# A change to a kernel

A Trainium2 kernel in raw Bass. Each change is traced through the code before it is run; then its result is given, and at the end why.

## The inputs

From the reference program:

~~~python
D_MODEL = 1024
BATCH = 1
SEQ = 256
DEPTH = 1
DEC_BATCH = 8
DEC_SEQ = 1
PAST_LEN = 1024
PAGE_SIZE = 128
CONV_WIDTH = D_MODEL // 4
CONV_K = 3
ATTN_HEAD_DIM = 64
ATTN_HEADS = (D_MODEL - CONV_WIDTH) // ATTN_HEAD_DIM
ATTN_WIDTH = ATTN_HEADS * ATTN_HEAD_DIM
D_MIX = CONV_WIDTH + ATTN_WIDTH
D_IN_PROJ = 3 * CONV_WIDTH + 3 * ATTN_WIDTH
DILATED_PATTERNS = ((128, 1), (512, 4), (2048, 16))
WINDOW_MAX = max(w for w, _ in DILATED_PATTERNS)
ATTN_SCALE = 1.0 / math.sqrt(ATTN_HEAD_DIM)
N_BUCKETS = 32
MAX_DISTANCE = WINDOW_MAX
MEM_TOKENS = 256
MEM_HEADS = 4
MEM_HEAD_DIM = D_MODEL // MEM_HEADS
MEM_WIDTH = MEM_HEADS * MEM_HEAD_DIM
MEM_SCALE = 1.0 / math.sqrt(MEM_HEAD_DIM)
N_EXPERTS = 32
TOP_K = 4
D_FF = D_MODEL
SWIGLU_LIMIT = 7.0
SWIGLU_ALPHA = 1.702
EXPERT_BLOCK = 128
LN_EPS = 1e-5
DEEPNORM_ALPHA = (2 * DEPTH) ** 0.25
DEEPNORM_BETA = (8 * DEPTH) ** -0.25
NEG_INF = -1e30
kernel_name = 'hymba_conv_dilated_attn_moe_decoder_step'
~~~

The reference program's inputs, by name, type and shape:

~~~text
x_prompt: float32 [1, 256, 1024]
x_sample: float32 [8, 1, 1024]
mem_prompt: float32 [1, 256, 1024]
cache_win_k: float32 [1, 8, 1024, 12, 64]
cache_win_v: float32 [1, 8, 1024, 12, 64]
state_conv: float32 [1, 8, 2, 256]
cache_mem_k: float32 [1, 8, 256, 4, 256]
cache_mem_v: float32 [1, 8, 256, 4, 256]
rel_bias_table: float32 [32, 12]
w_in: float32 [1, 1024, 3072]
w_conv: float32 [1, 3, 256]
w_out: float32 [1, 1024, 1024]
ln1_g: float32 [1, 1024]
ln1_b: float32 [1, 1024]
w_mem_q: float32 [1, 1024, 1024]
w_mem_k: float32 [1, 1024, 1024]
w_mem_v: float32 [1, 1024, 1024]
w_mem_o: float32 [1, 1024, 1024]
ln2_g: float32 [1, 1024]
ln2_b: float32 [1, 1024]
w_router: float32 [1, 1024, 32]
b_router: float32 [1, 32]
w_gate_up: float32 [1, 32, 1024, 2048]
b_gate_up: float32 [1, 32, 2048]
w_down: float32 [1, 32, 1024, 1024]
b_down: float32 [1, 32, 1024]
ln3_g: float32 [1, 1024]
ln3_b: float32 [1, 1024]
~~~

## The kernel

This version passes the check below. Parts that the changes do not touch are left out, as marked.

~~~python
import math
from contextlib import ExitStack
import numpy as np
import concourse.bass as bass
from concourse import mybir
F32 = mybir.dt.float32
BF16 = mybir.dt.bfloat16
F32R = mybir.dt.float32r
I32 = mybir.dt.int32
ALU = mybir.AluOpType
ACT = mybir.ActivationFunctionType
AX = mybir.AxisListType
P = 128
D = 1024
DC = D // P
NP_ = 256
NS = 8
T = NP_ + NS
TCH = [(0, P), (P, P), (2 * P, NS)]
CW = 256
H = 12
E = 64
AW = H * E
HP = H // 2
NPROJ = 3 * CW + 3 * AW
MH = 4
MT = 256
NX = 32
TOPK = 4
SLOTS = 64
EPS = 1e-5
ALPHA = 2 ** 0.25
PAST = 1024
PATTERNS = ((128, 1), (512, 4), (2048, 16))
# ... lines 35 to 41 stand in the diff
XSTART = 5
# ... lines 43 to 49 stand in the diff
    return sum(1 for w, s in PATTERNS if 0 <= d <= w and d % s == 0)
def bucket(d):
    half = 16
    if d < half:
# ... lines 54 to 84 left out
def stream():
    s = [("xp", 0)] + [("win", i) for i in range(4)] + [("mp", 0)] + [("win", i) for i in range(4, 12)]
    rows = lambda i: [("qb", i), ("wk", 2 * i), ("wk", 2 * i + 1)]
    s += rows(0) + [("wmv", 0)] + rows(1) + [("wmv", i) for i in range(1, 4)] + rows(2)
    s += [("wmk", i) for i in range(2)] + rows(3) + [("wmk", i) for i in range(2, 4)]
    s += [("wv", b) for b in range(NS)]
# ... lines 91 to 97 stand in the diff
NPRE = len(STREAM)
NATB = (4, 4, 6, 0, 2, 4, 6, 4)
KEYS_AT = (1, 2, 4, 5, 6, 7, 8, 10)
# ... lines 101 to 104 left out
def decoder_layer(nc, x_prompt, x_sample, mem_prompt, cache_win_k, cache_win_v, state_conv, cache_mem_k,
# ... lines 106 to 109 left out
    with ctx:
        def sem(name):
            return ctx.enter_context(nc.semaphore(name))
# ... lines 113 to 119 left out
        arena = ctx.enter_context(nc.sbuf_tensor("arena", [P, ARENA], F32))
# ... lines 121 to 125 left out
        ps = ctx.enter_context(nc.psum_tensor("ps", [P, 8, 512], F32))
        psf = ps[:, :, :].rearrange("p b n -> p (b n)")
# ... lines 128 to 149 left out
        ident = con("ident")
# ... lines 151 to 153 left out
        def tiny(n):
            a = cut[0]
            cut[0] += n
            assert cut[0] <= 700
            return small[:, a:a + n]
        a_xT = region(DC * T)
        xT = view(a_xT, DC, T)
        a_xh = region(3 * D)
        xh = view(a_xh, 3, D)
# ... lines 163 to 173 left out
        mixT = view(a_mix, DC, T)
        a_memT = region(DC * MT)
        memT = view(a_memT, DC, MT)
        memkT = view(a_memT, DC, MT)
        memk_nat = view(a_xh, 2, D)
# ... lines 179 to 208 left out
        gcol, bcol = ([par[:, 6 + DC * (2 * i + j):6 + DC * (2 * i + j) + DC] for i in range(2)] for j in range(2))
# ... lines 210 to 213 left out
        mv = tiny(6).rearrange("p (t n) -> p t n", t=3)
        rstd = tiny(6).rearrange("p (t n) -> p t n", t=3)
        tab = tiny(H)
        tab8 = tiny(NS * H)
        bsm = tiny(2 * H).rearrange("p (c h) -> p c h", c=2)
        brc = tiny(1)
        bself = tiny(1)
        warm = tiny(2)
# ... lines 222 to 227 stand in the diff
        one3 = tiny(NX)
        m0 = a_proj
        xTe = view(m0, DC, P)
# ... lines 231 to 283 left out
        s_half = sem("s_half")
        s_dn = sem("s_dn")
        s_dn_out = sem("s_dn_out")
# ... lines 287 to 291 left out
        s_nat_out = sem("s_nat_out")
        s_nat_act = sem("s_nat_act")
# ... lines 294 to 299 stand in the diff
        s_mr = sem("s_mr")
        s_alpha = sem("s_alpha")
# ... lines 302 to 312 left out
        s_av = sem("s_av")
        s_av_out = sem("s_av_out")
        s_kq = sem("s_kq")
        s_kr = sem("s_kr")
        s_mkT = sem("s_mkT")
        s_mkT_out = sem("s_mkT_out")
# ... lines 319 to 328 left out
        s_sat_out = sem("s_sat_out")
        s_selfw = sem("s_selfw")
        s_selfd = sem("s_selfd")
        s_ln = sem("s_ln")
        s_var = sem("s_var")
        s_sq = sem("s_sq")
        s_xh = sem("s_xh")
        s_lt = sem("s_lt")
        s_lt_out = sem("s_lt_out")
# ... lines 338 to 381 left out
        def arrived(eng, key):
            n = AT[key]
            if key[0] in ("qb", "mqb"):
                if key[0] == "qb":
                    eng.wait_ge(s_spread[key[1]], 16)
                else:
                    eng.wait_ge(s_mq[key[1]], 16)
                return
            eng.wait_ge(landed[n % RING], landed_at(n))
        def slot(key):
            return ring[:, AT[key] % RING, :]
        def quarters(key):
            return slot(key).rearrange("p (k n) -> p k n", k=4)
# ... lines 395 to 399 left out
        def reader_done(eng, n):
            what, i = STREAM[n]
            if what == "xp":
                eng.wait_ge(s_xT, DC)
            elif what == "mp":
# ... lines 405 to 410 stand in the diff
                else:
                    per = 2 if what in ("wmv", "wmk") else 4
                    eng.wait_ge(s_dn, TILE0[what] + per * (i // 2 + 1))
            elif what == "qb":
                eng.wait_ge(s_kq, 2 * i + 2)
            elif what == "wk":
                eng.wait_ge(s_kr, i + 1)
            elif what == "mqb":
                eng.wait_ge(s_kr2, KEYS_IN_TURN.index(2 * i + 1) + 1)
            elif what == "mk":
                eng.wait_ge(s_kr2, KEYS_IN_TURN.index(i) + 1)
            else:
                eng.wait_ge(s_sav, i // 4 + 1 + (2 if what == "mv" else 0))
# ... lines 424 to 433 left out
        def item_arrived(eng, r, m):
            base = 0 if m % ESLOTS < 4 else LBASE[(NPRE + m % ESLOTS - 4) % RING]
            eng.wait_ge(expert_landed(m), 48 * r + (16 * (m // ESLOTS) + 16 + base))
# ... lines 437 to 452 left out
        def _(sp):
# ... lines 454 to 463 left out
            for n, (what, i) in enumerate(STREAM):
# ... lines 465 to 472 left out
                elif what in GROUP0:
                    w = {"win": w_in, "wmk": w_mem_k, "wmv": w_mem_v, "wout": w_out, "wmq": w_mem_q,
                         "wmo": w_mem_o}[what][0]
                    r0, c0 = 512 * (i % 2), 512 * (i // 2)
# ... lines 477 to 553 left out
        def _(pool):
# ... lines 555 to 587 left out
            pool.dma_start(scratch_q, qs_nat[0:NS, 0:AW]).then_inc(s_qscr, 16)
            pool.wait_ge(s_qscr, 16)
# ... lines 590 to 609 left out
            pool.wait_ge(s_dn_out, 32)
            pool.dma_start(mrows(o_mv), memv).then_inc(s_mst, 16)
            pool.dma_start(mrows(o_mk), memk_nat).then_inc(s_mst, 16)
            pool.wait_ge(s_nat_out, 5)
            pool.dma_start(scratch_mq, qs_nat[0:NS, :]).then_inc(s_qscr, 16)
            pool.wait_ge(s_qscr, 32)
            for i in MEM_PAIRS:
# ... lines 617 to 623 stand in the diff
            pool.dma_start(yb[0:NX], b_down[0].rearrange("e (h n) -> e h n", h=2)).then_inc(s_first, 16)
            for t in range(2):
                pool.wait_ge(s_x2b, t + 1)
# ... lines 627 to 633 stand in the diff
        @block.scalar
        def _(act):
            def x_high(c):
                act.wait_ge(s_xT, c + 1)
                nc.scalar.copy(x_hi[c], ps[:, XBANK[c], 0:T]).then_inc(s_xhi, 1)
            def dense_out(n, dst, width, scale=1.0):
                act.wait_ge(s_dn, n + 1)
                nc.scalar.activation(dst, ps[:, n % 4, 0:width], ACT.Copy, scale=scale).then_inc(s_dn_out, 1)
# ... lines 642 to 653 left out
            def bias_part(i):
                n, half = (2 * NX, NX, 3 * NX)[i // 2], i % 2
# ... lines 656 to 684 left out
            def av_out(h):
                act.wait_ge(s_av, h + 1)
                r = E * (h % 2)
                nc.scalar.copy(mixT[r:r + E, 2 + h // 2, 0:NP_], ps[r:r + E, 7, 0:NP_]).then_inc(s_av_out, 1)
# ... lines 689 to 702 left out
            def sample_exp(k, n, own_score):
# ... lines 704 to 706 left out
                if own_score:
                    nc.scalar.activation(es[0:n, 256:257], ssm[0:n, 0:1], ACT.Exp,
                                         bias=ssm[0:n, 2:3]).then_inc(s_sex, 1)
            def sample_av_out(k, width):
                for g in range(2):
                    act.wait_ge(s_sav, 2 * k + g + 1)
# ... lines 713 to 735 stand in the diff
            sample_exp(0, NS * H, True)
            sample_av_out(0, AW)
            nc.scalar.activation(warm[:, 0:1], con("ones")[:, 0:1], ACT.Sqrt)
# ... lines 739 to 742 left out
            nc.scalar.copy(xh[:, 0, :], psf[:, 3072:4096]).then_inc(s_mqs_out, 1)
            for n in range(40, 48):
                dense_out(n, mqT[:, n - 40, 0:NP_], NP_, 1.0 / 16)
            for h in range(H, H + MH + 2):
# ... lines 747 to 750 left out
                if h >= H + 2:
                    act.wait_ge(s_av, h - 1)
                    j = h - 2 - H
                    nc.scalar.copy(mixT[:, 2 * j:2 * j + 2, 0:NP_],
                                   ps[:, 7, :].rearrange("p (c n) -> p c n", c=2)).then_inc(s_av_out, 1)
# ... lines 756 to 797 left out
        def _(dve):
            own = [0]
            def link(ins):
                own[0] += 1
                ins.then_inc(dve_own, 1)
                dve.wait_ge(dve_own, own[0])
# ... lines 804 to 833 left out
            def rows_out(k, dst, n, width):
                b = NATB[k]
                dve.wait_ge(s_nat, k + 1)
                nc.vector.tensor_copy(dst, psf[0:n, 512 * b:512 * b + width]).then_inc(s_nat_out, 1)
            def bias_rest(n, half, i):
                dve.wait_ge(s_bcut, i)
                cols = slice(D * half, D * half + D)
                nc.vector.tensor_tensor(bgu_f[0:n, cols], bgu_f[0:n, cols], bgu3[0:n, cols],
                                        ALU.subtract).then_inc(s_brest, 1)
# ... lines 843 to 848 left out
            for c in range(DC):
                dve.wait_ge(s_mT, c + 1)
                nc.vector.tensor_copy(memT[:, c, :], ps[:, 4 + c % 4, 0:MT]).then_inc(s_mT_out, 1)
# ... lines 852 to 855 left out
            low_parts(11, 12)
            link(nc.vector.tensor_tensor(one3[0:3 * NX, :], ident[0:3 * NX, 0:NX], ident[0:3 * NX, NX:2 * NX],
# ... lines 858 to 863 stand in the diff
            u = proj[:, GC0:GC0 + 2, :]
            link(nc.vector.tensor_tensor(u, u, proj[:, HH0:HH0 + 2, :], ALU.mult))
            low_parts(12, 13)
            nc.vector.tensor_copy(ur[:, :, 0:NS], u[:, :, NP_:T]).then_inc(s_conv, 1)
            nc.vector.tensor_copy(ur[:, :, NS:NS + 2], u[:, :, NP_ - 2:NP_]).then_inc(s_conv, 1)
# ... lines 869 to 884 left out
            def key_sums(kk, width, heads, b, n_products, done):
# ... lines 886 to 889 left out
                nc.vector.tensor_reduce(dst, src, AX.X, ALU.add).then_inc(done, 1)
# ... lines 891 to 901 left out
            nc.vector.tensor_copy(beforeb, con("before")).then_inc(s_low, 1)
# ... lines 903 to 910 left out
            def head_max(h):
# ... lines 912 to 917 left out
                for c, (a, z, w) in enumerate(((0, 128, 128), (128, 384, 0))):
                    nc.vector.tensor_tensor_reduce(lg[:, b, a:z], ps[:, 4 + b, a:z], bias_of(h)[:, w:256], 1.0, -3e38,
                                                   ALU.add, ALU.max, mx[:, b, c:c + 1]).then_inc(dve_own, 1)
                    own[0] += 1
                dve.wait_ge(dve_own, own[0])
                nc.vector.tensor_scalar(nm[:, b, :], mx[:, b, :], -1.0, None, ALU.mult).then_inc(s_nm, 1)
# ... lines 924 to 930 left out
            def key_scores(b):
                arrived(dve, ("mqb", b // 2))
                arrived(dve, ("mk", b))
                for c in range(2):
                    for h in range(MH):
                        k = halves(("mk", b))[:, c, MT * h:MT * h + MT]
                        q = slot(("mqb", b // 2))[:, (b % 2) * D + MT * h:(b % 2) * D + MT * h + MT]
                        to = (c * NS + b) * MH + h
                        ins = nc.vector.tensor_tensor_reduce(k, k, q, 1.0, 0.0, ALU.mult, ALU.add,
                                                             ssc[:, to:to + 1])
                ins.then_inc(s_kr2, 1)
            for step in range(H):
# ... lines 943 to 945 left out
                if step in KEYS_AT:
                    b = KEYS_AT.index(step)
# ... lines 948 to 956 stand in the diff
                    dve.wait_ge(s_selfw, 32)
                    link(nc.vector.tensor_tensor(sself[0:n, :], sself[0:n, :], bself[0:n, :], ALU.add))
                dve.wait_ge(s_sT, k + 1)
                link(nc.vector.tensor_reduce(ssm[0:n, 1:2], ps[0:n, 4, 0:256], AX.X, ALU.max))
                if k == 0:
                    link(nc.vector.tensor_copy(ssm[0:n, 0:1], sself[0:n, :]))
                    link(nc.vector.tensor_tensor(ssm[0:n, 1:2], ssm[0:n, 1:2], ssm[0:n, 0:1], ALU.max))
                nc.vector.tensor_scalar(ssm[0:n, 2:3], ssm[0:n, 1:2], -1.0, None, ALU.mult).then_inc(s_snm, 1)
                dve.wait_ge(s_sex, 2 if k == 0 else 3)
                if k == 0:
                    link(nc.vector.tensor_tensor(ssm[0:n, 3:4], ssm[0:n, 3:4], es[0:n, 256:257], ALU.add))
# ... lines 968 to 973 stand in the diff
                dve.wait_ge(s_spT, k + 1)
                if k == 0:
                    nc.vector.tensor_tensor(selfw[0:NS, 0:n], ps[0:NS, 6, 0:n], con("own")[0:NS, :],
                                            ALU.mult).then_inc(s_spT_out, 1)
                nc.vector.tensor_copy(pts[:, :, 0:n], ps[:, 5, 0:2 * n].rearrange("p (c n) -> p c n", c=2)).then_inc(
                    s_spT_out, 1)
            def sample_pick(k):
                for g in range(2):
                    dve.wait_ge(s_sat, 2 * k + g + 1)
                    base = 2048 + 1024 * g
                    c0 = NP_ + 4 * g
                    for c in range(HP if k == 0 else DC):
                        lanes = psf[:, base + P * c:base + P * c + P].rearrange("p (l h) -> p h l", l=4)
                        if k == 0:
                            for i in range(2):
                                r = E * i
                                nc.vector.tensor_copy(mixT[r:r + E, 2 + c, c0:c0 + 4],
# ... lines 991 to 1005 stand in the diff
                    if j == 0:
                        between()
                dve.wait_ge(dve_own, own[0])
                link(nc.vector.bn_aggr(mv[0:n, t, :], stats[0:n, t, :]))
# ... lines 1010 to 1016 stand in the diff
                                                   ALU.mult, ALU.mult).then_inc(s_mr, 1)
# ... lines 1018 to 1029 stand in the diff
                    n = TCH[t][1]
                    stats_of(2, i, t, LASTB[t])
                    if i:
                        nc.vector.scalar_tensor_tensor(
                            yo[0:n, t, :], psf[0:n, 512 * LASTB[t]:512 * LASTB[t] + D], mv[0:n, t, 0:1],
                            g3[0:n, 0, :], ALU.subtract, ALU.mult).then_inc(s_g3d, 1)
                    scale_of(2, i, t, i == 0)
                    if i:
# ... lines 1038 to 1054 stand in the diff
                s_nat_out, 1)
            for b in KEYS_IN_TURN[:KEYS_FIRST]:
                key_scores(b)
            def mem_head_max(h):
# ... lines 1059 to 1063 left out
                nc.vector.tensor_scalar(nm[:, b, :], mx[:, b, :], -1.0, None, ALU.mult).then_inc(s_nm, 1)
            mem_parts = ((0, 256), (256, 512))
            mem_head_max(H)
            for h in range(H, H + MH):
# ... lines 1068 to 1078 stand in the diff
                ins = nc.vector.memset(tl, 0.0)
                if tl is not yb:
                    own[0] += 1
# ... lines 1082 to 1085 left out
            nc.vector.tensor_scalar(lgTs[0:NX, :], ps[0:NX, 0, 0:T], brc[0:NX, :], None, ALU.add).then_inc(
# ... lines 1087 to 1103 left out
            for t in range(3):
                own[0] += 1
                nc.vector.tensor_tensor_scan(cum[:, t, :], con("ones")[:, 0:NX], eqm[:, t, :], left[:, t:t + 1],
                                             ALU.mult, ALU.add).then_inc(dve_own, 1)
# ... lines 1108 to 1212 left out
        def _(pe):
            mm = nc.tensor.matmul
            tp = nc.tensor.transpose
# ... lines 1216 to 1222 left out
            for c in range(DC):
# ... lines 1224 to 1229 left out
                tp(ps[:, b, NP_:T], xh[0:NS, 2, cols], ident[0:NS, 0:NS]).then_inc(s_xT, 1)
            def turn_memory():
# ... lines 1232 to 1234 left out
                for c in range(DC):
# ... lines 1236 to 1238 left out
                    tp(ps[:, 4 + c % 4, P:2 * P], m2_[:, 1, P * c:P * c + P], ident).then_inc(s_mT, 1)
            def small_turns():
# ... lines 1241 to 1249 left out
                for c in range(2):
                    tp(ps[:, 6, 16 * c:16 * c + 16], xh[0:2 * NS, 0, P * c:P * c + P], ident[0:2 * NS, 0:2 * NS])
                pe.wait_ge(s_par, 16 * 6)
                n_par = 6 + 4 * DC
                tp(ps[:, 6, 32:32 + n_par], par_rows[0:n_par, :], ident[0:n_par, 0:n_par]).then_inc(s_bt, 1)
# ... lines 1255 to 1261 stand in the diff
                n0 = TILE0[what] + count * (i // 2)
                for j in range(count):
                    n = n0 + j
                    if i % 2 == 0 and n >= 4:
                        pe.wait_ge(s_dn_out, n - 3)
                    out, lhs, rhs = tiles[j]
                    for k in range(4):
                        kk = 4 * (i % 2) + k
# ... lines 1270 to 1277 stand in the diff
                         lambda w, k, kk: x[:, kk, 0:width]) for j in range(4)]
            def token_rows(x):
# ... lines 1280 to 1282 left out
            def win_half(i):
                for p in (2 * i, 2 * i + 1):
                    pe.wait_ge(s_wlo, p + 1)
                    for j in range(4):
                        n = 4 * (i // 2) + j
                        if p % 4 == 0 and n >= 4:
                            pe.wait_ge(s_dn_out, n - 3)
# ... lines 1290 to 1296 left out
                        if p % 4 == 3:
                            ins.then_inc(s_dn, 1)
# ... lines 1299 to 1331 left out
            def scores(h):
# ... lines 1333 to 1338 left out
                mm(ps[:, b, P:3 * P], q[:, P:2 * P], k[:, 0:2 * P], start=True, stop=True).then_inc(s_sc, 1)
# ... lines 1340 to 1346 left out
            def values(h):
                pe.wait_ge(s_pt_out, h + 1)
                if h >= 1:
                    pe.wait_ge(s_av_out, h)
# ... lines 1351 to 1358 left out
            for step in range(H + 2):
# ... lines 1360 to 1363 left out
                if step >= 2:
                    values(step - 2)
# ... lines 1366 to 1393 stand in the diff
                if k == 0:
# ... lines 1395 to 1400 stand in the diff
                    for a in range(0, width, 512):
                        z = min(a + 512, width)
                        for t in terms:
                            for lane in range(4):
                                b = 4 * g + lane
                                if a == 0 and t == 0:
                                    arrived(pe, (vv, b))
                                out = psf[32 * lane:32 * lane + 32, 2048 + 1024 * g + a:2048 + 1024 * g + z]
                                if t < 2:
                                    w = pts[:, t, heads * b:heads * b + 32]
                                    v = halves((vv, b))[:, t, a:z]
                                else:
                                    w = selfw[0:NS, heads * b:heads * b + 32]
# ... lines 1414 to 1451 stand in the diff
                    arrived(pe, ("wmq", i))
                    w = quarters(("wmq", i))
                    for k in range(4):
                        ins = mm(ps[32 * k:32 * k + 32, 6 + i // 2, :], xT[:, 4 * (i % 2) + k, SROWS:SROWS + 32],
                                 w[:, k, :], start=(i % 2 == 0), stop=(i % 2 == 1), skip_group_check=True)
                ins.then_inc(s_mqs, 1)
            def sum_sample_queries():
                pe.wait_ge(s_mqs_out, 1)
                pe.wait_ge(s_pick, 1)
# ... lines 1461 to 1469 left out
            pe.wait_ge(s_dn_out, 48)
            for h in range(H, H + MH + 2):
# ... lines 1472 to 1482 left out
                if 1 <= j <= MH:
                    pe.wait_ge(s_pn, 2 * h)
                    pe.wait_ge(s_pt_out, h - 1)
                    for qc in range(2):
                        for mc in range(2):
# ... lines 1488 to 1493 stand in the diff
                    for ec in range(2):
                        c0 = MT * (j - 2) + P * ec
                        for mc in range(2):
# ... lines 1497 to 1506 stand in the diff
                ins = mm(ps[0:NX, 0, 0:T], wr[:, c, :], xT[:, c, :], start=(c == 0), stop=(c == 7))
            ins.then_inc(s_rt, 1)
            def x2_rows(t):
                (t0, n), b = TCH[t], (4, 6, 2)[t]
# ... lines 1511 to 1551 left out
            def gate_up(r, k, it):
                a = k % 2
                for c in range(-1, 8):
# ... lines 1555 to 1560 left out
                    for gu in range(2):
                        for j in range(2):
                            ins = mm(ps[64 * j:64 * j + 64, 6 * a + gu, :], x,
                                     w[:, D * gu + 512 * j:D * gu + 512 * j + 512], start=(c < 0), stop=(c == 7),
                                     skip_group_check=True)
# ... lines 1566 to 1582 left out
            def down(r, k):
                for i in range(4):
                    item_arrived(pe, r, ITEM_AT[k, 8 + i])
                    w = expert_slot(ITEM_AT[k, 8 + i]).rearrange("p (k n) -> p k n", k=2)
                    for kk in range(2):
                        m = 2 * i + kk
                        x = actT[:, m % 4, 64 * (m // 4):64 * (m // 4) + 64]
                        for j in range(2):
                            half = j if k % 2 == 0 else 1 - j
# ... lines 1592 to 1594 left out
            def scatter(it, c):
                half = c // 4
# ... lines 1597 to 1617 left out
            def sum_turned(t, half):
                t0, n = TCH[t]
                for c in range(4 * half, 4 * half + 4):
                    a = 512 * LASTB[t] + P * c
                    mm(psf[0:n, a:a + P], xT[:, c, t0:t0 + n], ident, start=(c % 4 == 0), stop=False,
                       skip_group_check=True)
# ... lines 1624 to 1653 left out
            for t in LORDER:
                t0, n = TCH[t]
# ... lines 1656 to 1683 left out
~~~

## The check

Each version is built for the chip and then run in the instruction-level simulator with its race detector on. The run must end, and the outputs must be finite and agree with the reference within bounds. A version can fail by a data race, a semaphore race, a deadlock, NaN or inf, wrong values, a read of memory that it has not written, or a refusal by the build. The simulator fills memory that was never written with NaN and refuses most reads of bytes that still belong to an earlier tile.

## Change 1, to the kernel above

~~~diff
--- before.py
+++ after.py
@@ -35,7 +35,7 @@
 NEG = -1e30
 RING = 12
 SHIFTS = 16
-ROWB = (4, 6, 0)
+ROWB = (4, 0)
 LASTB = (6, 2, 0)
 LORDER = (1, 0, 2)
 XBANK = (4, 5, 6, 7, 0, 1, 2, 3)
@@ -43,7 +43,7 @@
 BIAS_PARTS = (3, 5, 7, 9, 11, 13)
 MEM_PAIRS = (2, 0, 3, 1)
 KEYS_IN_TURN = (4, 5, 0, 1, 6, 7, 2, 3)
-KEYS_FIRST = 5
+KEYS_FIRST = 2
 SROWS = NP_ + NS - 32
 GB0, GC0, HH0, Q0, K0, V0 = 0, 2, 4, 6, 12, 18
 def reach(d):
@@ -91,7 +91,7 @@
     s += [("wout", i) for i in range(4)] + [("wmq", i) for i in range(4)]
     for i in MEM_PAIRS:
         s += [("mqb", i), ("mk", 2 * i), ("mk", 2 * i + 1)]
-    s += [("mv", b) for b in range(NS)] + [("wmo", i) for i in range(4)]
+    s += [("mv", b) for b in range(4)] + [("wmo", i) for i in range(4)] + [("mv", b) for b in range(4, NS)]
     return s
 STREAM = stream()
 AT = {key: n for n, key in enumerate(STREAM)}
@@ -222,6 +222,11 @@
         sself = tiny(1)
         dself = tiny(H)
         pick_s = tiny(NS)
+        mean_w = tiny(P)
+        squares_s = tab8[:, 0:DC * NS].rearrange("p (c n) -> p c n", c=DC)
+        sums_s = tab8[:, DC * NS:(DC + 2) * NS].rearrange("p (k n) -> p k n", k=2)
+        part_s = xh[:, 2, :]
+        x_s = xT[:, :, NP_:T]
         a_low = a_small + cut[0]
         tiny(P)
         beforeb, onesb = (arena[:, a_low + 64 * i:a_low + 64 * i + 64].bitcast(BF16) for i in range(2))
@@ -294,6 +299,17 @@
         s_qscr = sem("s_qscr")
         s_mq = [sem(f"s_mq{i}") for i in range(4)]
         s_kr2 = sem("s_kr2")
+        s_sd = sem("s_sd")
+        s_part = sem("s_part")
+        s_pk = sem("s_pk")
+        s_sx = sem("s_sx")
+        s_sm = sem("s_sm")
+        s_sx2 = sem("s_sx2")
+        s_sv = sem("s_sv")
+        s_sve = sem("s_sve")
+        s_svq = sem("s_svq")
+        s_xs = sem("s_xs")
+        s_mw = sem("s_mw")
         s_mqs = sem("s_mqs")
         s_mqs_out = sem("s_mqs_out")
         s_pick = sem("s_pick")
@@ -405,6 +421,8 @@
                 eng.wait_ge(s_mT, DC)
             elif what == "win":
                 piece_used(eng, 2 * i + 1)
+            elif what in ("wout", "wmo"):
+                eng.wait_ge(s_sd, 1 if what == "wout" else 2)
             elif what in GROUP0:
                 if i % 2 == 0:
                     eng.wait_ge(s_half, GROUP0[what] + i // 2 + 1 - GROUP0["wmv"])
@@ -617,7 +635,7 @@
                 spread("mqb", scratch_mq, D, i, s_mq[i])
             pool.wait_ge(s_kvst, 96)
             pool.dma_start(wr, w_router[0].rearrange("(c p) e -> p c e", p=P)).then_inc(s_late, 16)
-            pool.wait_ge(s_dn, 56)
+            pool.wait_ge(s_sd, 2)
             pool.dma_start(g3[:, 0, :], ln3_g.broadcast_to((P, D))).then_inc(s_g3, 16)
             pool.dma_start(g3[:, 1, :], ln3_b.broadcast_to((P, D))).then_inc(s_g3, 16)
             pool.wait_ge(s_yz, 1)
@@ -627,7 +645,7 @@
                 nc.gpsimd.tensor_tensor(x3[:, t, 2, :], rest[:, t, :], x3[:, t, 1, :], ALU.subtract).then_inc(s_x3, 1)
             y1 = yo[:, LORDER[0], :]
             pool.wait_ge(s_g3, 32)
-            pool.wait_ge(s_xh, 7)
+            pool.wait_ge(s_xh, 5)
             nc.gpsimd.tensor_tensor(y1, y1, g3[:, 0, :], ALU.mult).then_inc(s_y1, 1)
             pool.wait_ge(s_y1, 1)
             nc.gpsimd.tensor_tensor(y1, y1, g3[:, 1, :], ALU.add).then_inc(s_y1, 1)
@@ -713,23 +731,26 @@
                     nc.scalar.copy(avs[:, g, 0:width], psf[:, 2048 + 1024 * g:2048 + 1024 * g + width]).then_inc(
                         s_sav_out, 1)
             def layer_norm(k):
-                for t, (_, n) in enumerate(TCH):
-                    act.wait_ge(s_var, 3 * k + t + 1)
-                    nc.scalar.activation(rstd[0:n, t, 0:1], rstd[0:n, t, 0:1], ACT.Sqrt).then_inc(s_sq, 1)
-                    act.wait_ge(s_mr, 3 * k + t + 1)
-                    nc.scalar.activation(xh[0:n, t, :], psf[0:n, 512 * ROWB[t]:512 * ROWB[t] + D], ACT.Identity,
-                                         bias=mv[0:n, t, 1:2], scale=rstd[0:n, t, 1:2]).then_inc(s_xh, 1)
+                for t in range(2):
+                    act.wait_ge(s_var, 2 * k + t + 1)
+                    nc.scalar.activation(rstd[:, t, 0:1], rstd[:, t, 0:1], ACT.Sqrt).then_inc(s_sq, 1)
+                    act.wait_ge(s_mr, 2 * k + t + 1)
+                    nc.scalar.activation(xh[:, t, :], psf[:, 512 * ROWB[t]:512 * ROWB[t] + D], ACT.Identity,
+                                         bias=mv[:, t, 1:2], scale=rstd[:, t, 1:2]).then_inc(s_xh, 1)
                 for c in range(0, DC, 2):
+                    if c == 6:
+                        act.wait_ge(s_sve, k + 1)
+                        nc.scalar.activation(sums_s[:, 0, :], sums_s[:, 0, :], ACT.Sqrt).then_inc(s_svq, 1)
                     act.wait_ge(s_lt, DC * k + c + 1)
-                    nc.scalar.activation(xT[:, c, :], ps[:, 2 + c % 4, 0:T], ACT.Identity, bias=bcol[k][:, c:c + 1],
-                                         scale=gcol[k][:, c:c + 1]).then_inc(s_lt_out, 1)
+                    nc.scalar.activation(xT[:, c, 0:NP_], ps[:, 2 + c % 4, 0:NP_], ACT.Identity,
+                                         bias=bcol[k][:, c:c + 1], scale=gcol[k][:, c:c + 1]).then_inc(s_lt_out, 1)
             def last_layer_norm():
                 for i, t in enumerate(LORDER):
                     n = TCH[t][1]
-                    act.wait_ge(s_var, 6 + i + 1)
+                    act.wait_ge(s_var, 4 + i + 1)
                     nc.scalar.activation(rstd[0:n, t, 0:1], rstd[0:n, t, 0:1], ACT.Sqrt).then_inc(s_sq, 1)
                     if i == 0:
-                        act.wait_ge(s_mr, 6 + 1)
+                        act.wait_ge(s_mr, 4 + 1)
                         nc.scalar.activation(yo[0:n, t, :], psf[0:n, 512 * LASTB[t]:512 * LASTB[t] + D],
                                              ACT.Identity, bias=mv[0:n, t, 1:2], scale=rstd[0:n, t, 1:2]).then_inc(
                                                  s_xh, 1)
@@ -858,6 +879,10 @@
                                          ALU.add))
             link(nc.vector.tensor_tensor(one3[0:3 * NX, :], one3[0:3 * NX, :], ident[0:3 * NX, 2 * NX:3 * NX],
                                          ALU.add))
+            nc.vector.memset(mean_w, 1.0 / D).then_inc(s_mw, 1)
+            link(nc.vector.tensor_tensor(pick_s, ident[:, 24:32], ident[:, 56:64], ALU.add))
+            link(nc.vector.tensor_tensor(pick_s, pick_s, ident[:, 88:96], ALU.add))
+            nc.vector.tensor_tensor(pick_s, pick_s, ident[:, 120:128], ALU.add).then_inc(s_pick, 1)
             dve.wait_ge(s_dn_out, 6)
             dve.wait_ge(s_par, 16 * 6)
             dve.wait_ge(s_bt_out, 5)
@@ -948,9 +973,6 @@
                     key_products(b)
                     key_sums("wk", AW, H, b, b + 1, s_kr)
                 head_norm(step, ((0, 128), (128, 384)))
-            for c in range(DC):
-                dve.wait_ge(s_mkT, c + 1)
-                nc.vector.tensor_copy(memkT[:, c, :], ps[:, 4 + c % 4, 0:MT]).then_inc(s_mkT_out, 1)
             def sample_softmax(k, heads):
                 n = NS * heads
                 if k == 0:
@@ -968,6 +990,8 @@
                 link(nc.vector.reciprocal(ssm[0:n, 4:5], ssm[0:n, 3:4]))
                 w = 257 if k == 0 else 256
                 nc.vector.tensor_scalar(es[0:n, 0:w], es[0:n, 0:w], ssm[0:n, 4:5], None, ALU.mult).then_inc(s_spn, 1)
+            def sample_turned(k, heads):
+                n = NS * heads
                 link(nc.vector.memset(pts, 0.0))
                 if k == 0:
                     link(nc.vector.memset(selfw, 0.0))
@@ -991,15 +1015,15 @@
                                                       lanes[r:r + E, 2 * c + i, :]).then_inc(s_sat_out, 1)
                         else:
                             nc.vector.tensor_copy(mixT[:, c, c0:c0 + 4], lanes[:, c // 2, :]).then_inc(s_sat_out, 1)
-            def residual(n0):
-                for n in range(n0, n0 + DC):
+            def residual(n0, a, z):
+                for n in range(n0 + a, n0 + z):
                     dve.wait_ge(s_dn, n + 1)
-                    x = xT[:, n - n0, :]
-                    nc.vector.scalar_tensor_tensor(x, x, ALPHA, ps[:, n % 4, 0:T], ALU.mult, ALU.add).then_inc(
+                    x = xT[:, n - n0, 0:NP_]
+                    nc.vector.scalar_tensor_tensor(x, x, ALPHA, ps[:, n % 4, 0:NP_], ALU.mult, ALU.add).then_inc(
                         s_dn_out, 1)
             def stats_of(k, i, t, bank, between=lambda: None):
                 n = TCH[t][1]
-                dve.wait_ge(s_ln, 3 * k + i + 1)
+                dve.wait_ge(s_ln, 2 * k + i + 1)
                 for j in range(2):
                     own[0] += 1
                     nc.vector.bn_stats(stats[0:n, t, 6 * j:6 * j + 6], ps[0:n, bank + j, :]).then_inc(dve_own, 1)
@@ -1010,7 +1034,7 @@
                 nc.vector.tensor_scalar(rstd[0:n, t, 0:1], mv[0:n, t, 1:2], EPS, None, ALU.add).then_inc(s_var, 1)
             def scale_of(k, i, t, shift):
                 n = TCH[t][1]
-                dve.wait_ge(s_sq, 3 * k + i + 1)
+                dve.wait_ge(s_sq, 2 * k + i + 1)
                 link(nc.vector.reciprocal(rstd[0:n, t, 1:2], rstd[0:n, t, 0:1]))
                 if shift:
                     nc.vector.scalar_tensor_tensor(mv[0:n, t, 1:2], mv[0:n, t, 0:1], -1.0, rstd[0:n, t, 1:2],
@@ -1018,12 +1042,42 @@
             def layer_norm(k):
                 stats_of(k, 0, 0, ROWB[0])
                 stats_of(k, 1, 1, ROWB[1], lambda: scale_of(k, 0, 0, True))
-                stats_of(k, 2, 2, ROWB[2], lambda: scale_of(k, 1, 1, True))
-                scale_of(k, 2, 2, True)
-                for c in range(1, DC, 2):
+                dve.wait_ge(s_sd, k + 1)
+                if k == 1:
+                    dve.wait_ge(s_qscr, 32)
+                for half in range(2):
+                    nc.vector.tensor_copy(part_s[:, 512 * half:512 * half + 512], ps[:, 6 + half, :]).then_inc(
+                        s_part, 1)
+                    if half == 0:
+                        scale_of(k, 1, 1, True)
+                def scaled_out(c):
                     dve.wait_ge(s_lt, DC * k + c + 1)
-                    nc.vector.tensor_scalar(xT[:, c, :], ps[:, 2 + c % 4, 0:T], gcol[k][:, c:c + 1],
+                    nc.vector.tensor_scalar(xT[:, c, 0:NP_], ps[:, 2 + c % 4, 0:NP_], gcol[k][:, c:c + 1],
                                             bcol[k][:, c:c + 1], ALU.mult, ALU.add).then_inc(s_lt_odd, 1)
+                tokens = lambda v: v.unsqueeze(1).broadcast_to((P, DC, NS))
+                channels = lambda v: v.unsqueeze(2).broadcast_to((P, DC, NS))
+                dve.wait_ge(s_pk, k + 1)
+                link(nc.vector.scalar_tensor_tensor(x_s, x_s, ALPHA,
+                                                    ps[:, 6, 0:DC * NS].rearrange("p (c n) -> p c n", c=DC),
+                                                    ALU.mult, ALU.add))
+                nc.vector.tensor_reduce(sums_s[:, 0, :], x_s.rearrange("p c n -> p n c"), AX.X, ALU.add).then_inc(
+                    s_sx, 1)
+                scaled_out(1)
+                dve.wait_ge(s_sm, k + 1)
+                link(nc.vector.tensor_tensor(x_s, x_s, tokens(ps[:, 6, 64:64 + NS]), ALU.subtract))
+                link(nc.vector.tensor_tensor(squares_s, x_s, x_s, ALU.mult))
+                nc.vector.tensor_reduce(sums_s[:, 1, :], squares_s.rearrange("p c n -> p n c"), AX.X,
+                                        ALU.add).then_inc(s_sx2, 1)
+                scaled_out(3)
+                dve.wait_ge(s_sv, k + 1)
+                nc.vector.tensor_scalar(sums_s[:, 0, :], ps[:, 6, 72:72 + NS], EPS, None, ALU.add).then_inc(s_sve, 1)
+                scaled_out(5)
+                dve.wait_ge(s_svq, k + 1)
+                link(nc.vector.reciprocal(sums_s[:, 0, :], sums_s[:, 0, :]))
+                link(nc.vector.tensor_tensor(x_s, x_s, tokens(sums_s[:, 0, :]), ALU.mult))
+                link(nc.vector.tensor_tensor(x_s, x_s, channels(gcol[k]), ALU.mult))
+                nc.vector.tensor_tensor(x_s, x_s, channels(bcol[k]), ALU.add).then_inc(s_xs, 1)
+                scaled_out(7)
             def last_layer_norm():
                 dve.wait_ge(s_g3, 32)
                 for i, t in enumerate(LORDER):
@@ -1038,17 +1092,22 @@
                         dve.wait_ge(s_g3d, i)
                         nc.vector.scalar_tensor_tensor(yo[0:n, t, :], yo[0:n, t, :], rstd[0:n, t, 1:2],
                                                        g3[0:n, 1, :], ALU.mult, ALU.add).then_inc(s_yo, 1)
+            def memory_keys(c0):
+                for c in range(c0, c0 + 4):
+                    dve.wait_ge(s_mkT, c + 1)
+                    nc.vector.tensor_copy(memkT[:, c, :], ps[:, 4 + c % 4, 0:MT]).then_inc(s_mkT_out, 1)
+            memory_keys(0)
             dve.wait_ge(s_kr, NS)
             sc4 = ssc[:, 0:2 * NS * H].rearrange("p (c b h) -> p c b h", c=2, b=NS)
             for c in range(2):
                 nc.vector.tensor_tensor(sc4[:, c], sc4[:, c], bsm[:, c, :].unsqueeze(1).broadcast_to((P, NS, H)),
                                         ALU.add).then_inc(s_ss, 1)
+            memory_keys(4)
             sample_softmax(0, H)
+            residual(32, 0, 4)
+            sample_turned(0, H)
             sample_pick(0)
-            link(nc.vector.tensor_tensor(pick_s, ident[:, 24:32], ident[:, 56:64], ALU.add))
-            link(nc.vector.tensor_tensor(pick_s, pick_s, ident[:, 88:96], ALU.add))
-            nc.vector.tensor_tensor(pick_s, pick_s, ident[:, 120:128], ALU.add).then_inc(s_pick, 1)
-            residual(32)
+            residual(32, 4, 8)
             layer_norm(0)
             dve.wait_ge(s_nat, 8)
             nc.vector.tensor_scalar(qs_nat[0:NS, :], psf[0:NS, 2048:2048 + D], 1.0 / 16, None, ALU.mult).then_inc(
@@ -1068,11 +1127,15 @@
                 head_norm(h, mem_parts)
                 if h + 1 < H + MH:
                     mem_head_max(h + 1)
-                if h > H:
-                    key_scores(KEYS_IN_TURN[KEYS_FIRST + h - H - 1])
+                key_scores(KEYS_IN_TURN[KEYS_FIRST + h - H])
+            for b in KEYS_IN_TURN[KEYS_FIRST + MH:]:
+                key_scores(b)
+            residual(48, 0, 2)
             sample_softmax(1, MH)
+            residual(48, 2, 4)
+            sample_turned(1, MH)
             sample_pick(1)
-            residual(48)
+            residual(48, 4, 8)
             layer_norm(1)
             dve.wait_ge(s_kvst, 96)
             for tl in (lgt, posm, gat, SelT, yb):
@@ -1255,7 +1318,7 @@
             def stay_awake(n, out):
                 for _ in range(n):
                     mm(out, ident, ident, start=True, stop=True)
-            def dense_half(what, i, tiles):
+            def dense_half(what, i, tiles, behind=None):
                 arrived(pe, (what, i))
                 w = quarters((what, i))
                 count = len(tiles)
@@ -1270,8 +1333,10 @@
                         ins = mm(out(n), lhs(w, k, kk), rhs(w, k, kk), start=(kk == 0), stop=(kk == 7))
                     if i % 2:
                         ins.then_inc(s_dn, 1)
-                if i % 2 == 0:
-                    ins.then_inc(s_half, 1)
+                    if i % 2 == 0 and j == count - 1:
+                        ins.then_inc(s_half, 1)
+                    if behind and j in behind:
+                        behind[j]()
             def columns(x, width=T):
                 return [(lambda n: ps[:, n % 4, 0:width],
                          lambda w, k, kk, j=j: w[:, k, P * j:P * j + P],
@@ -1366,28 +1431,28 @@
                 f = FILL.get(step)
                 if f is not None:
                     dense_half("wmv" if f < 4 else "wmk", f % 4, token_rows(memT))
-            pe.wait_ge(s_dn_out, 32)
-            for c in range(DC):
-                if c == 0:
-                    pe.wait_ge(s_av_out, H)
-                if c >= 4:
-                    pe.wait_ge(s_mkT_out, c - 3)
-                for m in range(2):
-                    ins = tp(ps[:, 4 + c % 4, P * m:P * m + P], memk_nat[:, m, P * c:P * c + P], ident)
-                ins.then_inc(s_mkT, 1)
-            def sample_attention(k, heads, vv, width):
+            def memory_keys(c0):
+                pe.wait_ge(s_dn_out, 32)
+                pe.wait_ge(s_av_out, H)
+                for c in range(c0, c0 + 4):
+                    if c >= 4:
+                        pe.wait_ge(s_mkT_out, c - 3)
+                    for m in range(2):
+                        ins = tp(ps[:, 4 + c % 4, P * m:P * m + P], memk_nat[:, m, P * c:P * c + P], ident)
+                    ins.then_inc(s_mkT, 1)
+            def scores_turned(k, heads):
                 n = NS * heads
                 if k == 0:
                     pe.wait_ge(s_mkT_out, DC)
                     pe.wait_ge(s_ss, 2)
                 else:
                     pe.wait_ge(s_av_out, H + MH)
-                    stay_awake(4, ps[:, 7, 0:P])
                     pe.wait_ge(s_kr2, NS)
                 for c in range(2):
                     ins = tp(ps[0:n, 4, P * c:P * c + P], ssc[:, n * c:n * c + n], ident)
                 ins.then_inc(s_sT, 1)
-                stay_awake(6, ps[:, 5, 0:P])
+            def sample_probs(k, heads):
+                n = NS * heads
                 pe.wait_ge(s_spn, k + 1)
                 for c in range(2):
                     ins = tp(ps[:, 5, n * c:n * c + n], es[0:n, P * c:P * c + P], ident[0:n, 0:n])
@@ -1395,6 +1460,7 @@
                     ins = mm(ps[0:NS, 6, 0:n], es[0:n, 256:257].broadcast_to((n, NS)), ident[0:n, 0:n],
                              start=True, stop=True)
                 ins.then_inc(s_spT, 1)
+            def sample_values(k, heads, vv, width):
                 pe.wait_ge(s_spT_out, 2 if k == 0 else 3)
                 for g in range(2):
                     terms = [0, 1, 2] if k == 0 else [0, 1]
@@ -1414,38 +1480,68 @@
                                     v = vs_nat[0:NS, a:z]
                                 ins = mm(out, w, v, start=(t == 0), stop=(t == terms[-1]))
                     ins.then_inc(s_sav, 1)
+            def sample_values_turned(k, width):
                 for g in range(2):
                     pe.wait_ge(s_sav_out, 2 * k + g + 1)
                     for c in range(width // P):
                         a = 2048 + 1024 * g + P * c
                         ins = tp(psf[:, a:a + P], avs[:, g, P * c:P * c + P], ident)
                     ins.then_inc(s_sat, 1)
-            sample_attention(0, H, "wv", AW)
-            pe.wait_ge(s_sat_out, 2 * H)
-            for i in range(4):
-                dense_half("wout", i, columns(mixT))
+            memory_keys(0)
+            out_columns = columns(mixT, NP_)
+            dense_half("wout", 0, out_columns)
+            memory_keys(4)
+            scores_turned(0, H)
+            dense_half("wout", 1, out_columns)
+            sample_probs(0, H)
+            sample_values(0, H, "wv", AW)
+            dense_half("wout", 2, out_columns)
+            sample_values_turned(0, AW)
+            dense_half("wout", 3, out_columns)
+            def sample_dense(k, what):
+                pe.wait_ge(s_sat_out, 2 * H + 2 * DC * k)
+                for i in range(4):
+                    w = quarters((what, i))
+                    for j in range(4):
+                        ins = mm(ps[32 * j:32 * j + 32, 6 + i // 2, :], mixT[:, 4 * (i % 2) + j, SROWS:SROWS + 32],
+                                 w[:, j, :], start=(i % 2 == 0), stop=(i % 2 == 1), skip_group_check=True)
+                ins.then_inc(s_sd, 1)
+            def sample_columns(k):
+                pe.wait_ge(s_part, 2 * k + 2)
+                pe.wait_ge(s_pick, 1)
+                for c in range(DC):
+                    ins = mm(ps[:, 6, NS * c:NS * c + NS], part_s[:, P * c:P * c + P], pick_s, start=True, stop=True)
+                ins.then_inc(s_pk, 1)
             def layer_norm(k):
                 pe.wait_ge(s_dn_out, 40 if k == 0 else 56)
-                for t, (t0, n) in enumerate(TCH):
+                for t in range(2):
                     b = ROWB[t]
                     for c in range(DC):
-                        ins = tp(psf[0:n, 512 * b + P * c:512 * b + P * c + P], xT[:, c, t0:t0 + n], ident)
+                        ins = tp(psf[:, 512 * b + P * c:512 * b + P * c + P], xT[:, c, P * t:P * t + P], ident)
                     ins.then_inc(s_ln, 1)
-                for t, (t0, n) in enumerate(TCH):
-                    pe.wait_ge(s_xh, 3 * k + t + 1)
+                sample_dense(k, "wout" if k == 0 else "wmo")
+                for t in range(2):
+                    pe.wait_ge(s_xh, 2 * k + t + 1)
                     for c in range(4):
-                        ins = tp(ps[:, 2 + c, t0:t0 + n], xh[0:n, t, P * c:P * c + P], ident[0:n, 0:n])
-                        if t == 2:
+                        ins = tp(ps[:, 2 + c, P * t:P * t + P], xh[:, t, P * c:P * c + P], ident)
+                        if t == 1:
                             ins.then_inc(s_lt, 1)
-                    if t < 2:
-                        stay_awake(4, ps[:, 2, 384:512])
+                    if t == 0:
+                        sample_columns(k)
+                pe.wait_ge(s_mw, 1)
+                pe.wait_ge(s_sx, k + 1)
+                mm(ps[:, 6, 64:64 + NS], mean_w, sums_s[:, 0, :], start=True, stop=True).then_inc(s_sm, 1)
                 for c in range(4, DC):
                     pe.wait_ge(s_lt_odd if c % 2 else s_lt_out, 4 * k + (c - 4) // 2 + 1)
-                    for t, (t0, n) in enumerate(TCH):
-                        ins = tp(ps[:, 2 + c % 4, t0:t0 + n], xh[0:n, t, P * c:P * c + P], ident[0:n, 0:n])
+                    for t in range(2):
+                        ins = tp(ps[:, 2 + c % 4, P * t:P * t + P], xh[:, t, P * c:P * c + P], ident)
                     ins.then_inc(s_lt, 1)
+                    if c == 5:
+                        pe.wait_ge(s_sx2, k + 1)
+                        mm(ps[:, 6, 72:72 + NS], mean_w, sums_s[:, 1, :], start=True, stop=True).then_inc(s_sv, 1)
                 pe.wait_ge(s_lt_out, 4 * k + 4)
                 pe.wait_ge(s_lt_odd, 4 * k + 4)
+                pe.wait_ge(s_xs, k + 1)
             layer_norm(0)
             def sample_queries():
                 for i in range(4):
@@ -1488,6 +1584,9 @@
                             ins = tp(ps[:, 6, MT * mc + P * qc:MT * mc + P * qc + P],
                                      lg[:, (h - 1) % 2, MT * qc + P * mc:MT * qc + P * mc + P], ident)
                     ins.then_inc(s_pt, 1)
+                if j == MH + 1:
+                    pe.wait_ge(s_av_out, H + 2)
+                    dense_half("wmo", 0, out_columns)
                 if j >= 2:
                     pe.wait_ge(s_pt_out, h - 1)
                     pe.wait_ge(s_av_out, h - 2)
@@ -1497,10 +1596,14 @@
                             ins = mm(ps[:, 7, NP_ * ec:NP_ * ec + NP_], memv[:, mc, c0:c0 + P],
                                      pt[:, h % 2, MT * mc:MT * mc + MT], start=(mc == 0), stop=(mc == 1))
                     ins.then_inc(s_av, 1)
-            sample_attention(1, MH, "mv", D)
-            pe.wait_ge(s_sat_out, 2 * H + 2 * DC)
-            for i in range(4):
-                dense_half("wmo", i, columns(mixT))
+            def after_scores():
+                sample_probs(1, MH)
+            def after_probs():
+                sample_values(1, MH, "mv", D)
+            pe.wait_ge(s_av_out, H + MH)
+            dense_half("wmo", 1, out_columns, {1: lambda: scores_turned(1, MH), 3: after_scores})
+            dense_half("wmo", 2, out_columns, {0: after_probs})
+            dense_half("wmo", 3, out_columns, {0: lambda: sample_values_turned(1, D)})
             layer_norm(1)
             pe.wait_ge(s_late, 16)
             for c in range(DC):
~~~

### Trace

1. Hunks in order.
   - ROWB becomes (4, 0). KEYS_FIRST becomes 2. In the stream `wmo` moves between `mv` 3 and `mv` 4.
   - New `mean_w` (128 columns). Views `squares_s` and `sums_s` on `tab8`, `part_s` on `xh[:, 2, :]`, `x_s` on xT's sample columns. Eleven new semaphores.
   - `reader_done` for wout/wmo waits on s_sd, pool's g3 wait becomes s_sd 2, and s_xh 7 becomes 5.
   - Scalar layer norm: two token tiles, 256 columns, and a Sqrt on `sums_s`.
   - Vector: `pick_s` moves early, softmax splits from `sample_turned`, residual splits, and the sample norm runs in column form.
   - Tensor: wout/wmo interleave with memory keys and sample attention, wmo 1 to 3 through `behind`. `sample_dense` and `sample_columns` use banks 6 and 7.

2. Sizes. `tab8` has NS*H = 96 columns. `squares_s` takes 64 and `sums_s` takes 64..80, so they fit. The visible `tiny` calls, with `mean_w`, come to about 457 of 700. The omitted ones are not printed, so the total cannot be formed.

3. Counts. Each layer norm now gives two s_ln, s_var, s_sq, s_mr and s_xh, hence four before the last one. `stats_of` waits `2 * k + i + 1`, which is 5 for k=2, i=0. Scalar waits `4 + i + 1` and `4 + 1`. Pool's s_xh 5 is the last norm's single one. All agree.

4. Does the wout section deadlock? Tensor: memory_keys(0), wout0, memory_keys(4) (s_mkT_out 1..4), scores_turned (s_mkT_out 8, s_ss 2), wout1, probs (s_spn 1), values (s_spT_out 2), wout2, values_turned, wout3. Vector: memory_keys(0), s_ss, memory_keys(4), softmax, residual 32..35, sample_turned, pick, residual 36..39. Residual needs s_dn 33..36 from wout1, which tensor issues before probs. wout2's n=36..39 wait s_dn_out 33..36, given before sample_turned. Residual 36..39 needs s_dn 37..40 from wout3. No cycle.

5. Is an open accumulation broken? wout0 leaves groups open in banks 0..3 until wout1. The instructions between are transposes into banks 4..7 and bank 4. The Trainium skill says a first matmul clears bits of its own bank only, so the sums survive. The same holds for wmo0, with values into bank 7, and for wmo2 with its `behind` calls into banks 4..7.

6. The wmo section. wmo0 at j=5 reads mixT chunks 0..3 after s_av_out H+2, which the scalar copies for j=0,1 give (chunks 0..3). wmo1 waits H+MH. After its j=1, scores_turned waits s_kr2 8. Vector has issued all eight key_scores (2 + 4 + 2) before residual(48,0,2), which needs s_dn 50, already issued. After j=3, probs waits s_spn 2; softmax needs s_sT, and s_sex 3, which scalar gives after s_snm 2. residual(48,2,4) needs s_dn 52, incremented before `behind[3]`. wmo2's j=0 waits s_dn_out 49. Then after_probs waits s_spT_out 3, which follows residual(48,2,4). wmo3's j=0 gives s_dn 53 and the turns; pick precedes residual(48,4,8). Closed.

7. Ring. With wout at n0: wmq n0+4, triples n0+8..19, mv0-3 n0+20..23, wmo n0+24..27, mv4-7 n0+28..31. wmo0..3 take slots of mk0, mk1, mqb3, mk6. Those need s_kr2 counts 3, 4, 6, 5, all reached inside the head loop, which does not need wmo. mv4-7 need mk7, mqb1, mk2, mk3, done after the loop without wmo. Successors of wout (n0+12..15) wait s_sd 1, after sample_dense read all four slots. g=0 reads mv0-3 and g=1 mv4-7. No cycle.

8. Banks in layer norm. Transposed rows use banks 4,5 (t=0) and 0,1 (t=1). Tensor writes 4,5 before the s_sat_out wait in sample_dense: can pick still be reading them? It waits s_dn_out 40 (or 56), whose last increments sit behind `sample_pick` on the vector queue. The Trainium skill calls that queue strict FIFO, so picks precede them. sample_dense then waits 24 and 40, matching 2·6·2 and +2·8. Transposes to banks 2..5 for t=0 wait s_xh 2k+1, after scalar read 4,5. Bank 0,1 reads by scalar overlap only banks 2..7.

9. Bank 6 traffic. sample_columns waits s_part 2k+2, so both part copies are over. The mean matmul waits s_sx, after vector's linked read of columns 0..63. The variance matmul waits s_sx2, after columns 64..71 were read. Vector reads 72..79 after s_sv. Each pair is ordered both ways. The next user, sample_queries, follows the s_xs wait.

10. Cross waits in the tail. Tensor c=4 needs s_lt_out +1, c=5 needs s_lt_odd +1 from scaled_out(1). Then tensor waits s_sx2, given before scaled_out(3). Scalar at c==6 waits s_sve; vector gives it after s_sv and before scaled_out(5), which needs s_lt 6, already issued. c=7 needs scaled_out(3). s_svq then frees vector; scaled_out(7) needs s_lt 8, which needs nothing later from vector. Closed.

11. Values. sample_dense puts four K-chunk lanes on partitions 32j..32j+31; tokens 232..263 put samples on rows 24..31 of each lane. `pick_s` selects 24, 56, 88, 120 through ident, so `part_s.T @ pick_s` gives channel by token, the right residual. `mean_w` = 1/1024 sums partitions into a mean, and centred squares give the variance. Sqrt, reciprocal, gain and bias follow. Each operand pair has at most one PSUM input.

12. `part_s` moves the writing of xh row 2 from scalar to vector: can an earlier reader be left? If it shares bytes with qs_nat, the first DMA is done before `qb` spreads, which vector waits for; k=1 adds s_qscr 32. Tensor reads end before the write, since vector waits s_sd. The layout of qs_nat and vs_nat is in omitted lines, and so is what the cache stores read; this remains unproved. `pick_s` and `mean_w` have private columns, set early and waited on by s_pick and s_mw.

13. `xT` sample columns: residual and scalar now touch only 0..255, so `x_s` has vector as sole writer. Tensor's later readers wait s_xs. g3 loads at s_sd 2, after every wmo matmul including the sample ones.

14. Weighing: no printed line yields a fault. The riskiest new access is vector's write of `part_s`, closed by s_sd and s_qscr as far as the printed lines go; next is the transpose into banks 4,5, closed by s_dn_out behind pick. The forecast is that the version passes.

Verdict before the run: it passes the check (chance of passing: 77 in 100).

### Result

The version passed the check. It also gave the right result on a Trainium2 chip.

## Why change 1 passed

A near version failed with a data race:

~~~text
RaceCondition: Single-core race (core 0)
READ(arena) without proper synchronization with prior op WRITE(arena) which is Activation instruction #160, but this READ is only synchronized with Activation instructions through #159.
Prior Instruction I-1581 : ACT TensorCopy wait:S[s_av]>=16 out=[dt.float32@arena_set+17105:[[19886, 128], [264, 2], [1, 256]]] in=[dt.float32@ps_set+3584:[[4096, 128], [1, 512]]]  update:S[s_av_out]++1
[cut]
~~~

From that version to this one:

~~~diff
--- before.py
+++ after.py
@@ -636,5 +636,5 @@
             pool.wait_ge(s_kvst, 96)
             pool.dma_start(wr, w_router[0].rearrange("(c p) e -> p c e", p=P)).then_inc(s_late, 16)
-            pool.wait_ge(s_dn, 56)
+            pool.wait_ge(s_sd, 2)
             pool.dma_start(g3[:, 0, :], ln3_g.broadcast_to((P, D))).then_inc(s_g3, 16)
             pool.dma_start(g3[:, 1, :], ln3_b.broadcast_to((P, D))).then_inc(s_g3, 16)
@@ -1585,4 +1585,7 @@
                                      lg[:, (h - 1) % 2, MT * qc + P * mc:MT * qc + P * mc + P], ident)
                     ins.then_inc(s_pt, 1)
+                if j == MH + 1:
+                    pe.wait_ge(s_av_out, H + 2)
+                    dense_half("wmo", 0, out_columns)
                 if j >= 2:
                     pe.wait_ge(s_pt_out, h - 1)
@@ -1598,5 +1601,5 @@
             def after_probs():
                 sample_values(1, MH, "mv", D)
-            dense_half("wmo", 0, out_columns)
+            pe.wait_ge(s_av_out, H + MH)
             dense_half("wmo", 1, out_columns, {1: lambda: scores_turned(1, MH), 3: after_scores})
             dense_half("wmo", 2, out_columns, {0: after_probs})
~~~

The easiest place to break is the second half of the memory output projection. `dense_half("wmo", 1, ...)` multiplies mixT chunks 4 to 7, since `kk = 4 * (i % 2) + k`. Scalar writes those chunks in pairs, and the last pair, 6 and 7 (j=3), comes with its copy after s_av 16, which raises s_av_out to 16.

In the tensor loop's last trip (h=17) the wait `pe.wait_ge(s_av_out, h - 2)` asks only 15, so it covers chunks 0 to 5. In the near version the wait for 16 stood only inside `scores_turned`, which runs after j=1 of `wmo` 1. Its j=0 and j=1 matmuls therefore read chunks 6 and 7 with nothing ordering them behind that copy.

The message fits: the writer waits `S[s_av]>=16`, writes two chunks and bumps s_av_out, and the read is synchronised only through the scalar instruction before it. The reader is not named; the `wmo` 1 matmul at j=0, kk=6 is the likely one.

This version puts `pe.wait_ge(s_av_out, H + MH)` directly before `wmo` 1. The moved `wmo` 0 needs only chunks 0 to 3, which its `H + 2` (14) covers. In the kernel before the change, `sample_attention` made that wait before any `wmo` half. The deciding rule, that a read must have proper synchronization with a prior write by another engine, here through a wait, comes from the message and the code.

The trace in hindsight. The forecast was right. Step 6 decided it with "wmo1 waits H+MH", and it matched chunks 0..3 to `H + 2`. It did not say that the loop's own wait stops at 15, and step 14 ranked `part_s` and banks 4,5 as riskiest instead.

Step 7 is false in "need mk7, mqb1, mk2, mk3, done after the loop": mk7 needs s_kr2 6, which is reached inside the head loop, in its trip h = H + 3; only 7 and 8 come after.

The other counts hold. Step 12 rested on left-out lines about qs_nat and the cache stores, and step 2 on an unprinted total; the pass settles both for this check, and the chip gave the right result.

To carry over. When a shared wait is moved into a callback that runs partway through a loop of matmuls, find which chunks the matmuls before the callback read, and check that an earlier wait covers the last writer of each.
